# A change to a kernel

A Trainium2 kernel in raw Bass. Each change is traced through the code before it is run; then its result is given, and at the end why.

## The inputs

From the reference program:

~~~python
D_MODEL = 4096
BATCH = 1
SEQ = 256
DEPTH = 2
HEAD_DIM = 128
D_MIX = D_MODEL
BRANCH_WIDTH = D_MIX // 4
GLA_HEADS = BRANCH_WIDTH // HEAD_DIM
GLA_DK = HEAD_DIM // 2
GLA_DV = HEAD_DIM
GLA_RANK = 16
GLA_TAU = 16.0
GLA_CHUNK = 64
SWA_HEADS = BRANCH_WIDTH // HEAD_DIM
SWA_KV_HEADS = SWA_HEADS // 4
SWA_GROUP = SWA_HEADS // SWA_KV_HEADS
SWA_WINDOW = 128
DIFF_HEADS = BRANCH_WIDTH // HEAD_DIM
DIFF_DQK = HEAD_DIM // 2
DIFF_DV = HEAD_DIM
Q_BLOCK = 128
LRU_WIDTH = BRANCH_WIDTH
LRU_BLOCKS = BRANCH_WIDTH // HEAD_DIM
LRU_BLOCK_DIM = LRU_WIDTH // LRU_BLOCKS
LRU_C = 8.0
CONV_WIDTH = 4
NORM_EPS = 1e-6
IN_SPLITS = (
    GLA_HEADS * GLA_DK, GLA_HEADS * GLA_DK, GLA_HEADS * GLA_DV, GLA_RANK,
    SWA_HEADS * HEAD_DIM, SWA_KV_HEADS * HEAD_DIM, SWA_KV_HEADS * HEAD_DIM,
    DIFF_HEADS * 2 * DIFF_DQK, DIFF_HEADS * 2 * DIFF_DQK, DIFF_HEADS * DIFF_DV,
    LRU_WIDTH, D_MIX,
)
D_IN = sum(IN_SPLITS)
kernel_name = 'hybrid_parallel_heads_block'
~~~

The reference program's inputs, by name, type and shape:

~~~text
x: float32 [1, 256, 4096]
norm_w: float32 [2, 4096]
w_in: float32 [2, 4096, 11792]
w_out: float32 [2, 4096, 4096]
gla_w_up: float32 [2, 16, 512]
gla_b_up: float32 [2, 512]
gla_norm_w: float32 [2, 128]
swa_q_norm: float32 [2, 128]
swa_k_norm: float32 [2, 128]
swa_sinks: float32 [2, 8]
diff_q_norm: float32 [2, 64]
diff_k_norm: float32 [2, 64]
diff_lq1: float32 [2, 64]
diff_lk1: float32 [2, 64]
diff_lq2: float32 [2, 64]
diff_lk2: float32 [2, 64]
diff_out_norm: float32 [2, 128]
lru_conv_w: float32 [2, 4, 1024]
lru_conv_b: float32 [2, 1024]
lru_w_r: float32 [2, 8, 128, 128]
lru_b_r: float32 [2, 1024]
lru_w_i: float32 [2, 8, 128, 128]
lru_b_i: float32 [2, 1024]
lru_lambda: float32 [2, 1024]
~~~

## The kernel

This version passes the check below. Parts that the changes do not touch are left out, as marked.

~~~python
import math
from contextlib import ExitStack
import concourse.bass as bass
from concourse import mybir
F32 = mybir.dt.float32
F32R = mybir.dt.float32r
ALU = mybir.AluOpType
ACT = mybir.ActivationFunctionType
AX = mybir.AxisListType
P = 128
def hybrid_trunk(nc, x, norm_w, w_in, w_out, gla_w_up, gla_b_up, gla_norm_w,
                 swa_q_norm, swa_k_norm, swa_sinks, diff_q_norm, diff_k_norm,
                 diff_lq1, diff_lk1, diff_lq2, diff_lk2, diff_out_norm,
                 lru_conv_w, lru_conv_b, lru_w_r, lru_b_r, lru_w_i, lru_b_i, lru_lambda, out):
    DEPTH, D, D_IN = w_in.shape
    SEQ = x.shape[1]
    T = SEQ // P
    KT = D // P
    NC = 512
    KG = 2
    NG = KT // KG
    RAW = HI = 6
    RANK = gla_w_up.shape[1]
    AR = 2 * RANK
    BW = D // 4
# ... lines 26 to 29 left out
    TAU = 16.0
# ... lines 31 to 37 left out
    assert C_GATE + D == D_IN
    J_GQ, J_GK, J_GV, J_SQ, J_RX, J_KV, J_DQ, J_DK, J_DV, J_GATE, J_OUT, CHUNKS = \
# ... lines 40 to 46 stand in the diff
    LATE = (4, 5, 6, 9, 10, 11, 12, 13, 14)
    DIFF_PE = ({0: "turn", 1: "scores", 5: "wT", 6: "o"}, {7: "turn", 8: "scores", 12: "wT", 13: "o"})
# ... lines 49 to 58 stand in the diff
    X_ORDER = (6, 7, 8, 0, 1, 2, 3, 4, 5, 9, 10, 11, 12, 13, 14, 15)
    Q_NORM, Q_LRU, Q_SQ, Q_SK, Q_DQ, Q_DK, Q_LAM, Q_YS, Q_SINK, Q_SLOPE, NQ = \
        0, 32, 104, 105, 106, 107, 108, 112, 144, 152, 160
    ctx = ExitStack()
    with ctx:
        def sb(name, shape, dt=F32):
            return ctx.enter_context(nc.sbuf_tensor(name, shape, dt))
        def sem(name):
# ... lines 67 to 72 stand in the diff
        W_AT = -(-nc.sbuf_base // 32) * 32
        w_raw = sb("w_raw", [P, RAW, KG, NC])
        w_lo = nc.alloc_sbuf_tensor_at("w_lo", [P, RAW, KG, NC], F32R, offset=W_AT)
        w_hi = sb("w_hi", [P, HI, KG, NC], F32R)
        stage = sb("stage", [P, T, NC])
        wa = sb("wa", [P, KT, AR], F32R)
# ... lines 79 to 83 left out
        rstd = sb("rstd", [P, T])
# ... lines 85 to 89 left out
        Y = YB[:, 0:6 * BW].rearrange("p (t n) -> p t n", t=T)
# ... lines 91 to 112 left out
        g_aT = cut(2688, 256)
# ... lines 114 to 133 left out
        d_sm = small[:, 32:64]
# ... lines 135 to 140 stand in the diff
        b_raw = YB[:, 5120:6656].rearrange("p (m n) -> p m n", m=3)
        A_raw = nc.alloc_sbuf_tensor_at("act_raw", [P, KT, 2, SEQ], F32, offset=A_AT)
        main = [ctx.enter_context(nc.psum_tensor(f"main{t}", [P, NC], F32)) for t in range(T)]
        M = [ctx.enter_context(nc.psum_tensor(f"mixer{k}", [P, NC], F32)) for k in range(6)]
        norm_in, rows_in = sem("norm_in"), sem("rows_in")
        consts, consts_dve, zeros_ready = sem("consts"), sem("consts_dve"), sem("zeros_ready")
        norm_turned, norm_ready = sem("norm_turned"), sem("norm_ready")
        par_turned, par_chain, par_exp_in, par_exp = sem("par_turned"), sem("par_chain"), sem("par_exp_in"), sem("par_exp")
        w_landed = [sem(f"w_landed{s}") for s in range(RAW)]
        w_hi_ready, w_lo_ready, w_used = sem("w_hi_ready"), sem("w_lo_ready"), sem("w_used")
        a_hi, a_lo = sem("act_hi_ready"), sem("act_lo_ready")
        main0_ready, main_free = sem("main0_ready"), sem("main_free")
        wa_landed, wa_hi_ready, wa_lo_ready = sem("wa_landed"), sem("wa_hi_ready"), sem("wa_lo_ready")
        gate_mult, gate_T, gate_F = sem("gate_mult"), sem("gate_turned"), sem("gate_ready")
        gla_zero = sem("gla_zero")
        rx_out, rx_T, rx_F = sem("rx_out"), sem("rx_turned"), sem("rx_copied")
        a_sum, a_copied, a_ready, a_up = sem("a_summed"), sem("a_copied"), sem("a_ready"), sem("a_up")
        rs_wide, aT_step, up_zero = sem("rstd_wide"), sem("aT_step"), sem("up_zero")
        G = {n: sem("gla_" + n) for n in
             "logit e l1 g b exps dec turned k ksturned ks U S AT ATcopied ATmasked o sq ssq rstd y".split()}
        S = {n: sem("swa_" + n) for n in
             "sq ssq rstd qn turned qT scores s max neg p sink den rden pT pTc o y".split()}
        K = {n: sem("swak_" + n) for n in "ssq rstd kn turned kT".split()}
        L = {n: sem("lru_" + n) for n in
             "w_landed c0 c1 c2 xc gates r i t a ln1 d ix sf u h".split()}
        DF = {n: sem("diff_" + n) for n in
              "ssq sqk rstd qkn turned qkT scores s max neg p rp coef w0 w wT wTc o osq orstd y".split()}
        x_in = [sem(f"x_in{i}") for i in range(9)]
        x_T, x_F = sem("x_turned"), sem("x_copied")
        x_sq_dve, x_sq_act = sem("x_squared_dve"), sem("x_squared_act")
        x_loaded, x_added, x_stored = [sem(f"x_loaded{q}") for q in range(2)], sem("x_added"), sem("x_stored")
        end_stored = sem("end_stored")
        rs_sum, rs_ready = sem("rs_sum"), sem("rs_ready")
        C = [[main[0], M[3]], [main[1], M[4]]]
# ... lines 175 to 180 stand in the diff
        block = ctx.enter_context(nc.Block())
        X_PIECES = ((0, NC // 2), (NC // 2, NC // 2)) + tuple((i * NC, NC) for i in range(1, 8))
        def piece_of(q):
            return q if q < 2 else q // 2 + 1
        def group(layer, j, g):
            return (layer * CHUNKS + j) * NG + g
        def evacuated(layer, j):
            return (layer * CHUNKS + j + 1) * T
        def split_at(layer, stage_of, g):
# ... lines 190 to 207 stand in the diff
            return F[:, k * SEQ + t * P:k * SEQ + (t + 1) * P]
        @block.sync
# ... lines 210 to 220 stand in the diff
                    sp.wait_ge(w_used, n - RAW + 1)
                sp.dma_start(w_raw[:, n % RAW, :, :], src.rearrange("(k p) n -> p k n", p=P)
                             ).then_inc(w_landed[n % RAW], 16)
            def x_piece(i):
                base, size = X_PIECES[i]
                cols = slice(base, base + size)
# ... lines 227 to 235 left out
            x_piece(4)
# ... lines 237 to 243 stand in the diff
                        if n >= 4:
                            weights(layer, j, g)
                for c in range(PAIRS):
                    for s in range(2 * NG):
                        weights(layer, J_OUT + 2 * c, s)
            f = DEPTH * PAIRS - 1
            for b in range(2):
                for t in range(T):
                    sp.wait_ge(x_added, f * 4 + 2 * b + t + 1)
                    col = D - 2 * NC + b * NC
# ... lines 254 to 258 left out
        def _(pool):
            pool.memset(ident[:, :], 0.0).then_inc(consts, 1)
            pool.wait_ge(consts, 1)
            pool.affine_select(out=ident[:, :], in_=ident[:, :], compare_op=ALU.not_equal, fill=1.0,
                               base=0, pattern=[[-1, P]], channel_multiplier=1).then_inc(consts, 1)
# ... lines 264 to 272 left out
            pool.affine_select(out=dist[:, 0:P], in_=dist[:, 0:P], compare_op=ALU.is_ge, fill=MASKED,
                               base=0, pattern=[[-1, P]], channel_multiplier=1).then_inc(consts, 1)
# ... lines 275 to 294 left out
            def load_x(layer, c):
# ... lines 296 to 303 left out
                src = x if layer == 0 else out
# ... lines 305 to 314 left out
            def rows(dst, src):
# ... lines 316 to 346 left out
        def _(act):
            def split_hi(layer, stage_of, g):
# ... lines 349 to 356 left out
                base = Q_YS if stage_of else Q_NORM
                for k in range(KG * g, KG * g + KG):
                    ins = act.activation(A[:, k, 0, :], F[:, k * SEQ:(k + 1) * SEQ], ACT.Copy,
                                         scale=par[:, layer, base + k:base + k + 1])
                ins.then_inc(a_hi, 1)
            def split_input_hi(q):
                act.wait_ge(x_T, q + 1)
                for k in range(KG):
                    kt = KG * q + k
                    ins = act.activation(A[:, kt, 0, :], M[2 + q % 4][:, k * SEQ:(k + 1) * SEQ], ACT.Copy,
                                         scale=par[:, 0, Q_NORM + kt:Q_NORM + kt + 1])
                ins.then_inc(a_hi, 1)
            def hi(layer, j, g):
                n = group(layer, j, g)
                act.wait_ge(w_landed[n % RAW], 16 * (n // RAW + 1))
                if n >= HI:
                    act.wait_ge(w_used, n - HI + 1)
                act.activation(w_hi[:, n % HI, :, :], w_raw[:, n % RAW, :, :],
                               ACT.Copy).then_inc(w_hi_ready, 1)
# ... lines 376 to 382 stand in the diff
            def rsqrt(dst, src, n, done, u):
                act.activation(dst, src, ACT.Ln, scale=1.0 / n, bias=eps[:, :]).then_inc(done, 1)
                act.wait_ge(done, 2 * u - 1)
                act.activation(dst, dst, ACT.Exp, scale=-0.5).then_inc(done, 1)
            def gla(u, g):
                if g == 2:
# ... lines 389 to 391 left out
                    act.activation(g_e, g_e, ACT.Exp, scale=-1.0).then_inc(G["e"], 1)
                    act.wait_ge(G["e"], u * 2 + 2)
                    act.activation(g_l1, g_e, ACT.Ln, bias=one[:, :]).then_inc(G["l1"], 1)
                if g == 4:
# ... lines 396 to 399 left out
                    for c in range(2 * T):
                        ins = act.activation(g_es[:, c * DK:(c + 1) * DK], g_b[:, c * DK:(c + 1) * DK], ACT.Exp,
                                             scale=-1.0 / TAU, bias=g_end[:, c:c + 1])
# ... lines 403 to 462 left out
            def diff(layer, head, s):
                u = layer * 8 + head
                col = 2 * BW + head * P
# ... lines 466 to 481 left out
                if s == "out":
# ... lines 483 to 490 left out
                    for t in range(T):
                        ins = act.activation(Y[:, t, col:col + P], M[4][:, t * P:(t + 1) * P], ACT.Copy,
                                             scale=small[:, 28 + t:29 + t])
                    ins.then_inc(DF["y"], 1)
            def hi_out(layer, c, s):
                n = pair_group(layer, c, s)
                act.wait_ge(w_landed[n % RAW], 16 * (n // RAW + 1))
                act.wait_ge(w_used, n - HI + 1)
                fast = is_fast(s) and s % 2
                if fast:
                    u = fast_number(layer, c, ORDER[s // 2])
                    act.wait_ge(b_sum, 3 * u + 1)
                act.activation(w_hi[:, n % HI, :, :], w_raw[:, n % RAW, :, :], ACT.Copy).then_inc(w_hi_ready, 1)
                if fast:
# ... lines 505 to 510 stand in the diff
            def difference_hi(layer, r):
                k = KG * FAST[r]
                act.wait_ge(s_sum, summed(layer, r, "difference"))
                act.activation(A[:, k, 0, P:2 * P], A_raw[:, k, 1, P:2 * P], ACT.Copy,
                               scale=y_scale(layer, k)).then_inc(s_hi, 1)
            def gate_out(layer, i, g, hooks=(8, 10)):
                if g in hooks and i < 6:
                    half = hooks.index(g)
                    act.wait_ge(gate_T, layer * 16 + i * 2 + half + 1)
                    base = i * 1024 + half * 512
                    act.activation(F[:, base:base + 512], M[5][:, :], ACT.Copy).then_inc(gate_F, 1)
# ... lines 522 to 533 left out
            def copy_x(f, h):
                act.wait_ge(x_T, NG + f * 4 + h + 1)
                base = f % PAIRS * 2048 + h * 512
# ... lines 537 to 552 left out
            def next_chunk(layer, g):
# ... lines 554 to 563 left out
                if g == 12:
                    act.wait_ge(rs_sum, layer + 1)
                    rsqrt(rstd[:, :], small[:, 30:32], D, rs_ready, layer + 1)
            def project(layer, j, t):
                done = j - 1
                if done == J_GQ:
                    if t == 0:
                        act.wait_ge(rs_ready, 2 * (layer + 1))
# ... lines 572 to 580 stand in the diff
                elif done in J_RX:
                    i = J_RX.index(done)
                    if t == 0 and i:
                        act.wait_ge(rx_T, layer * 4 + 2)
                    elif t == 0 and layer:
                        act.wait_ge(gate_T, layer * 16)
                    evacuate(layer, done, t, stage, ACT.Copy)
                    if t:
                        act.wait_ge(main_free, evacuated(layer, done))
                        act.sem_inc(rx_out, 1)
                elif done == J_KV:
                    evacuate(layer, done, t, skv, ACT.Copy)
                elif done < J_DK:
                    base = (done - J_DQ) * NC + 2 * BW
                    evacuate(layer, done, t, Y[:, :, base:base + NC], ACT.Copy)
                elif done < J_DV:
                    base = (done - J_DK) * NC
                    evacuate(layer, done, t, dk[:, :, base:base + NC], ACT.Copy)
                elif done < J_GATE:
                    base = (done - J_DV) * NC
                    evacuate(layer, done, t, dv[:, :, base:base + NC], ACT.Copy)
                else:
                    if t == 0:
                        act.preload_act_table_set("silu_and_others")
                        if done > J_GATE:
                            act.wait_ge(gate_T, layer * 16 + (done - J_GATE) * 2)
                        else:
                            act.wait_ge(rx_T, layer * 4 + 4)
                    evacuate(layer, done, t, stage, ACT.Silu)
                    if t:
                        act.preload_act_table_set("natural_log_exp_and_others")
            act.dma_start(MIX[0:64, 0:128], norm_w.rearrange("l (k p) -> (l k) p", p=P)).then_inc(norm_in, 16)
            act.preload_act_table_set("natural_log_exp_and_others")
            act.wait_ge(norm_ready, 1)
            split_input_hi(0)
# ... lines 616 to 627 stand in the diff
                        if j == 0 and layer == 0:
                            first_chunk(g)
                        if j == 0 and layer:
                            next_chunk(layer, g)
                        if j == 1 and layer == 0 and g in (7, 9):
                            act.wait_ge(par_exp_in, 1 if g == 7 else 2)
                            if g == 7:
# ... lines 635 to 646 stand in the diff
                            swa_keys(layer, g)
                        if j == J_RX[0] + 2 and g == 2:
                            copy_rx(layer, 0, 0, 4)
                            copy_rx(layer, 0, 1, 5)
                        if j == J_RX[1] + 1 and g in (6, 13):
                            copy_rx(layer, 1, (6, 13).index(g), 4)
# ... lines 653 to 688 left out
        def _(dve):
            def split_lo(layer, stage_of, g):
                dve.wait_ge(a_hi, split_at(layer, stage_of, g if stage_of else X_ORDER.index(g)))
                base = Q_YS if stage_of else Q_NORM
# ... lines 693 to 711 left out
            def lo_out(layer, c, s):
                n = pair_group(layer, c, s)
                fast = is_fast(s)
                u = fast_number(layer, c, ORDER[s // 2]) if fast else 0
                raw = w_raw[:, n % RAW, :, :]
                if fast and s % 2 == 0:
                    for q in (n, n + 1):
                        dve.wait_ge(w_landed[q % RAW], 16 * (q // RAW + 1))
                    second = w_raw[:, (n + 1) % RAW, :, :]
                    dve.tensor_tensor(second[:, 0, :], second[:, 0, :], raw[:, 0, :], ALU.subtract).then_inc(b_sum, 1)
                    dve.wait_ge(b_sum, 3 * u + 1)
                    dve.wait_ge(b_used, u)
                    dve.tensor_tensor(b_raw[:, 0, :], second[:, 0, :], second[:, 1, :], ALU.subtract).then_inc(b_sum, 1)
                    dve.wait_ge(b_sum, 3 * u + 2)
                    dve.tensor_tensor(b_raw[:, 1:3, :], raw, b_raw[:, 0:1, :].to_broadcast([P, 2, NC]),
                                      ALU.add).then_inc(b_sum, 1)
                    dve.wait_ge(b_sum, 3 * u + 3)
                dve.wait_ge(w_hi_ready, n + 1)
                dve.tensor_tensor(w_lo[:, n % RAW, :, :], raw, w_hi[:, n % HI, :, :].bitcast(F32),
                                  ALU.subtract).then_inc(w_lo_ready, 1)
# ... lines 732 to 737 stand in the diff
                p0, p1 = y_scale(layer, k), y_scale(layer, k + 1)
                dve.wait_ge(gate_F, layer * 16 + FAST[r] + 1)
                dve.tensor_scalar(S[:, 2, :], y_T(k + 1, 1), p1, None, ALU.mult).then_inc(s_sum, 1)
                for q, (m, src, scale, m1, op) in enumerate(((0, y_T(k, 1), p0, 2, ALU.add), (1, y_T(k, 0), p0, 0, ALU.subtract),
                                                             (2, y_T(k + 1, 0), p1, 1, ALU.add))):
                    dve.wait_ge(s_sum, summed(layer, r, q + 1))
                    dve.scalar_tensor_tensor(out=S[:, m, :], in0=src, scalar=scale, in1=S[:, m1, :],
                                             op0=ALU.mult, op1=op).then_inc(s_sum, 1)
            def sums_lo(layer, r):
                dve.wait_ge(s_hi, sums_split(layer, r))
                dve.tensor_tensor(A_S[:, r, 1, :, :], S_raw[:, r, :, :], A_S[:, r, 0, :, :].bitcast(F32),
                                  ALU.subtract).then_inc(s_ready, 1)
            def difference(layer, r):
                k = KG * FAST[r]
                dve.wait_ge(a_lo, split_at(layer, 1, FAST[r]))
# ... lines 753 to 761 left out
            def gla(layer, i, g):
# ... lines 763 to 782 left out
                if g == 11:
                    dve.wait_ge(G["U"], u + 1)
                    dve.wait_ge(G["dec"], u + 1)
                    for k, (bank, off) in enumerate(((4, 0), (5, 0), (4, P))):
                        src = M[bank][:, off:off + P]
# ... lines 788 to 833 left out
            def swa(layer, i, g):
                u = layer * 8 + i
                col = i * P + BW
# ... lines 837 to 896 left out
            def gate_mult_h(layer, i, g, hooks=(7, 9)):
                if g in hooks and i >= 6:
                    half = hooks.index(g)
                    dve.wait_ge(gate_T, layer * 16 + i * 2 + half + 1)
                    base = i * 1024 + half * 512
# ... lines 902 to 905 left out
            def gate_mult_last(layer):
                for half, bank in enumerate((M[5], M[2])):
                    dve.wait_ge(gate_T, layer * 16 + 14 + half + 1)
                    base = 7 * 1024 + half * 512
# ... lines 910 to 913 left out
            def diff(layer, head, s):
# ... lines 915 to 946 left out
                if s == "w":
# ... lines 948 to 961 left out
                    dve.scalar_tensor_tensor(out=d_w[:, P:384], in0=d_p[:, 512:768], scalar=d_sm[:, 27:28],
                                             in1=d_w[:, P:384], op0=ALU.mult, op1=ALU.add).then_inc(DF["w"], 1)
# ... lines 964 to 966 left out
            def gate_mult_y(layer, i):
                dve.wait_ge(main_free, evacuated(layer, J_GATE + i))
                dve.tensor_tensor(stage[:, :, :], stage[:, :, :], Y[:, :, i * NC:(i + 1) * NC],
                                  ALU.mult).then_inc(gate_mult, 1)
            def x_at(f, t, b):
# ... lines 972 to 979 stand in the diff
                                                      (x_at(f, 0, 1), x_at(f, 0, 1), P5[:, :]), (p_sum, p_sum, P7[:, :]),
                                                      (x_at(f, 1, 0), x_at(f, 1, 0), p_sum), (x_at(f, 1, 1), x_at(f, 1, 1), p_sum))):
                    dve.wait_ge(p_added, done + q + 1)
                    dve.tensor_tensor(out_, in0, in1, ALU.add).then_inc(p_added, 1)
# ... lines 984 to 994 stand in the diff
                    dve.wait_ge(main_free, done + t + 1)
                    dve.sem_inc(x_added, 1)
            def x_rms(layer):
# ... lines 998 to 1000 left out
                dve.tensor_reduce(small[:, 30:32], ssq[:, :, :], AX.X, ALU.add).then_inc(rs_sum, 1)
            def widen_rstd(layer):
                if layer:
                    dve.wait_ge(x_stored, layer * PAIRS * 16)
                dve.memset(g_aT, 0.0).then_inc(aT_step, 1)
                dve.wait_ge(aT_step, layer * 2 + 1)
                dve.memset(g_aT[AR:AR + 1, :], 1.0)
                dve.wait_ge(rs_ready, 2 * (layer + 1))
                dve.tensor_copy(rstd_wide, rstd[:, :].unsqueeze(2).to_broadcast([P, T, AR])).then_inc(rs_wide, 1)
# ... lines 1010 to 1122 left out
            dve.wait_ge(norm_ready, 1)
            split_input_lo(0)
# ... lines 1125 to 1133 stand in the diff
                            first_chunk(g)
                        if j == 0 and layer:
# ... lines 1136 to 1150 stand in the diff
                            swa_keys(layer, g)
# ... lines 1152 to 1198 left out
        def _(pe):
            def mm(out_, lhsT, rhs, start, stop):
                return pe.matmul(out_, lhsT, rhs, start=start, stop=stop, skip_group_check=True)
            def chunk_group(layer, j, g):
# ... lines 1203 to 1209 stand in the diff
                    tt = slice(t * P, (t + 1) * P)
                    for k in range(KG):
                        kt = KG * g + k
                        mm(main[t][:, :], A[:, kt, 0, tt], hi[:, k, :], kt == 0, False)
                        mm(main[t][:, :], A[:, kt, 0, tt], lo[:, k, :], False, False)
                        ins = mm(main[t][:, :], A[:, kt, 1, tt], hi[:, k, :], False, kt == KT - 1)
                    if g == NG - 1 and t == 0:
                        ins.then_inc(main0_ready, 1)
                return ins
            def turn_input(q):
# ... lines 1220 to 1223 left out
                for k in range(KG):
                    for t in range(T):
                        c = KG * q + k
                        ins = pe.transpose(M[2 + q % 4][:, (2 * k + t) * P:(2 * k + t + 1) * P],
                                           x_in_sb[:, t, c * P:(c + 1) * P], ident[:, :])
# ... lines 1229 to 1235 stand in the diff
                        ins = pe.transpose(X_BANKS[h][:, (2 * k + t) * P:(2 * k + t + 1) * P],
                                           x_pair[f % 2][:, t, c * P:(c + 1) * P], ident[:, :])
                ins.then_inc(x_T, 1)
            def product(bank, a_hi_, a_lo_, b_hi_, b_lo_, first, last):
                mm(bank[:, :], a_hi_, b_hi_, first, False)
                mm(bank[:, :], a_hi_, b_lo_, False, False)
# ... lines 1242 to 1255 stand in the diff
                    for k in range(KG):
                        kt = KG * ORDER[pos] + k
                        ins = product(C[t][b], A[:, kt, 0, tt], A[:, kt, 1, tt], hi[:, k, :], lo[:, k, :],
                                      pos == 0 and k == 0, pos == NG - 1 and k == KG - 1)
                    if pos == NG - 1 and t == 0:
                        ins.then_inc(c_ready, 1)
# ... lines 1262 to 1268 stand in the diff
                u = fast_number(layer, c, g)
                first, last = pos == FIRST_FAST, pos == LAST_FAST
                k0, k1 = KG * g, KG * g + 1
                hi, lo = w_hi[:, n % HI, :, :], w_lo[:, n % RAW, :, :]
# ... lines 1273 to 1295 stand in the diff
                            False, False).then_inc(b_used, 1)
            def rank(layer):
                pe.wait_ge(rs_wide, layer + 1)
                if layer:
                    pe.wait_ge(x_F, layer * 16)
                for t in range(T):
                    mm(M[0][0:AR, t * P:(t + 1) * P], rstd_wide[:, t, :], ident[:, :], t == 0, True)
                pe.wait_ge(wa_lo_ready, layer + 1)
                for k in range(KT):
                    ins = mm(M[1][0:AR, :], wa[:, k, :], A[:, k, :, :].rearrange("p q n -> p (q n)"),
                             k == 0, k == KT - 1)
                ins.then_inc(a_sum, 1)
            def turn_rx(layer, i, half, bank):
                pe.wait_ge(rx_out, layer * 2 + i + 1)
                if i == 0:
                    pe.wait_ge(G["S"], (layer * 4 + J_RX[0] + 1 - J_GLA) * 3 + 3)
                else:
                    pe.wait_ge(rx_F, layer * 4 + 2 + half)
                for k in range(2):
                    for t in range(T):
                        c = 2 * half + k
                        ins = pe.transpose(M[bank][:, (2 * k + t) * P:(2 * k + t + 1) * P],
                                           stage[:, t, c * P:(c + 1) * P], ident[:, :])
# ... lines 1319 to 1325 stand in the diff
                u = layer * 4 + i
                vcol = i * 2 * P
# ... lines 1328 to 1333 stand in the diff
                                           ident[:, :])
# ... lines 1335 to 1463 left out
            turn_input(1)
# ... lines 1465 to 1471 stand in the diff
                            pe.wait_ge(a_lo, split_at(0, 0, g))
                        elif j == 0:
                            pe.wait_ge(a_lo, split_at(layer, 0, X_ORDER.index(g)))
                        chunk_group(layer, j, g).then_inc(w_used, 1)
                        if j == 0 and layer == 0 and g + 2 < NG:
                            turn_input(g + 2)
# ... lines 1478 to 1492 stand in the diff
                            turn_rx(layer, 0, 1, 5)
                        if j == J_RX[1] + 1 and g in (4, 10):
                            turn_rx(layer, 1, (4, 10).index(g), 4)
# ... lines 1496 to 1546 left out
~~~

## The check

Each version is built for the chip and then run in the instruction-level simulator with its race detector on. The run must end, and the outputs must be finite and agree with the reference within bounds. A version can fail by a data race, a semaphore race, a deadlock, NaN or inf, wrong values, a read of memory that it has not written, or a refusal by the build. The simulator fills memory that was never written with NaN and refuses most reads of bytes that still belong to an earlier tile. The race detector takes semaphore waits and drains, with what follows from them, as order. Queue order serves between TensorE's matmuls and transposes, except in the row-tile case below; on another engine it does not order a compute instruction's write after an earlier compute instruction's read, whatever the distance. It also counts as data races, when nothing orders them, two engines on one PSUM bank and 32-partition quadrant, reads included; two matmuls from different row tiles of one tiling mode into one bank and quadrant; and two Pool instructions in which different Q7 cores both read or both write the same 16 partitions, the cores being counted from each operand's start partition. A wait on an engine's compute instruction covers its earlier compute instructions. Most reads of SBUF or PSUM bytes last written under another tensor's name are refused, padding included.

## Change 1, to the kernel above

~~~diff
--- before.py
+++ after.py
@@ -40,7 +40,6 @@
         0, 1, 2, (4, 8), (5, 7), 6, 9, 11, 13, 15, 23, 31
     IN_COLS = ([i * NC for i in range(4)] + [C_SWA, C_RX, C_SWA + 2 * NC, C_RX + NC, C_SWA + NC]
                + [C_DIFF + i * NC for i in range(6)] + [C_GATE + i * NC for i in range(8)])
-    J_RANK = J_GV
     J_GLA, J_KEYS, J_SWA, J_DIFF = J_GV + 2, J_KV + 1, J_KV + 2, J_GATE + 1
     N_ROWS = 13 + 5 * DEPTH
     LEAVES = ((0, 1), (2, 2))
@@ -49,10 +48,12 @@
     DIFF_ACT = ({3: "turned", 6: "exp", 9: "out"}, {10: "turned", 12: "exp", 15: "out"})
     DIFF_DVE = ({4: "scores", 6: "w", 7: "wT"}, {11: "scores", 12: "w", 14: "wT"})
     PAIRS = (CHUNKS - J_OUT) // 2
+    VALUES = -1
     ORDER = (6, 7, 8, 0, 9, 1, 10, 2, 11, 3, 12, 4, 13, 5, 14, 15)
     FAST = (0, 1, 2, 3, 4, 5)
     NF = len(FAST)
     FIRST_FAST, LAST_FAST = 3, 13
+    X_SUMS = (4, 6, 8, 10, 12, 14)
     Y_SPLIT = {3: 9, 5: 10, 7: 11, 9: 12, 11: 13, 13: 14, 15: 15}
     X_SPLIT = {5: 6, 8: 7, 9: 8, 13: 0, 17: 1, 21: 2, 25: 3, 29: 4}
     X_LATER = {5: (9,), 6: (10,), 7: (11, 12), 8: (13,), 9: (14,), 10: (15,)}
@@ -67,6 +68,7 @@
             return ctx.enter_context(nc.semaphore(name))
         A_AT = -(-nc.sbuf_base // 32) * 32
         A = sb("act", [P, KT, 2, SEQ], F32R)
+        F_AT = -(-nc.sbuf_base // 32) * 32
         F = sb("act_T", [P, KT * SEQ])
         YB_AT = -(-nc.sbuf_base // 32) * 32
         YB = sb("mix_Y", [P, T * D])
@@ -135,6 +137,9 @@
         x_pair = [cut(q * 2048, 2048).rearrange("p (t n) -> p t n", t=T) for q in range(2)]
         x_sq, p_sum = stage[:, 1, :], stage[:, 0, :]
         A_S = nc.alloc_sbuf_tensor_at("sums", [P, NF, 2, 3, P], F32R, offset=YB_AT)
+        X_S = nc.alloc_sbuf_tensor_at("x_sums", [P, NF, 2, 4, P], F32R, offset=F_AT + 2048 * 4)
+        X_S_raw = F[:, 2048:2048 + NF * 1024].rearrange("p (r q m n) -> p r q m n", r=NF, q=2, m=4)[:, :, 1, :, :]
+        x_whole = YB[:, 4096:4608].rearrange("p (k n) -> p k n", k=2)
         b_lo = nc.alloc_sbuf_tensor_at("b_lo", [P, 3, NC], F32R, offset=YB_AT + 5120 * 4)
         b_hi = nc.alloc_sbuf_tensor_at("b_hi", [P, 3, NC], F32R, offset=YB_AT + 6656 * 4)
         S_raw = YB[:, 0:NF * 768].rearrange("p (r q m n) -> p r q m n", r=NF, q=2, m=3)[:, :, 1, :, :]
@@ -175,6 +180,7 @@
         P1, P5, P6, P7 = M[0], M[1], M[2], M[5]
         X_BANKS = (M[0], M[1], M[2], M[5])
         c_ready, p_done, p_added = sem("c_ready"), sem("p_done"), sem("p_added")
+        p_copied = sem("p_copied")
         s_sum, s_hi, s_ready = sem("s_summed"), sem("s_hi_ready"), sem("s_ready")
         b_sum = sem("b_summed")
         b_hi_ready, b_lo_ready, b_used = sem("b_hi_ready"), sem("b_lo_ready"), sem("b_used")
@@ -190,18 +196,30 @@
             return (layer * 2 + stage_of) * NG + g + 1
         LAST = DEPTH - 1
         def pair_group(layer, c, s):
-            return group(layer, J_OUT + 2 * c, s)
+            return group(layer, J_GV if c == VALUES else J_OUT + 2 * c, s)
+        def pair_number(layer, c):
+            return layer * (PAIRS + 1) + c + 1
         def fast_number(layer, c, g):
-            return (layer * PAIRS + c) * NF + FAST.index(g)
+            return pair_number(layer, c) * NF + FAST.index(g)
+        def shared_added(layer, c):
+            return layer * (5 + PAIRS * P_STEPS) + (5 + c * P_STEPS if c >= 0 else 0)
+        def whole_chunks(layer, j):
+            return layer * (J_OUT - 2) + (j + 1 if j < J_GV else j - 1)
         def is_fast(s):
             return ORDER[s // 2] in FAST
         def summed(layer, r, step):
-            return layer * 5 * NF + (4 * NF + r + 1 if step == "difference" else 4 * r + step)
+            return layer * 10 * NF + 5 * NF + (4 * NF + r + 1 if step == "difference" else 4 * r + step)
         def sums_split(layer, r):
-            return layer * 2 * NF + r + 1
+            return layer * 3 * NF + NF + r + 1
         def differences_split(layer, r):
-            return layer * 2 * NF + NF + r + 1
+            return layer * 3 * NF + 2 * NF + r + 1
+        def x_summed(layer, r, step):
+            return layer * 10 * NF + 5 * r + step
+        def x_sums_split(layer, r):
+            return layer * 3 * NF + r + 1
         P_STEPS = 8
+        def values(t, b):
+            return Y[:, t, b * NC:(b + 1) * NC]
         def y_scale(layer, k):
             return par[:, layer, Q_YS + k:Q_YS + k + 1]
         def y_T(k, t):
@@ -210,11 +228,13 @@
         def _(sp):
             def weights(layer, j, g):
                 n = group(layer, j, g)
+                paired = j == J_GV or j >= J_OUT
+                q = ORDER[g // 2] if paired else g
+                rows = slice(q * KG * P, (q + 1) * KG * P)
                 if j < J_OUT:
-                    rows = slice(g * KG * P, (g + 1) * KG * P)
-                    src = w_in[layer, rows, IN_COLS[j]:IN_COLS[j] + NC]
+                    col = IN_COLS[j + g % 2 if paired else j]
+                    src = w_in[layer, rows, col:col + NC]
                 else:
-                    rows = slice(ORDER[g // 2] * KG * P, (ORDER[g // 2] + 1) * KG * P)
                     col = (j - J_OUT + g % 2) * NC
                     src = w_out[layer, rows, col:col + NC]
                 if n >= RAW:
@@ -237,7 +257,7 @@
             weights(0, 0, 3)
             for layer in range(DEPTH):
                 for j in range(J_OUT):
-                    for g in range(NG):
+                    for g in range(0 if j == J_GV + 1 else 2 * NG if j == J_GV else NG):
                         n = group(layer, j, g)
                         if n in (5, 7, 9, 11):
                             x_piece((n + 5) // 2)
@@ -376,7 +396,7 @@
             def evacuate(layer, j, t, dst, func):
                 n = layer * CHUNKS + j
                 if t == 0:
-                    act.wait_ge(main0_ready, layer * J_OUT + j + 1)
+                    act.wait_ge(main0_ready, whole_chunks(layer, j))
                 else:
                     act.wait_ge(w_used, n * NG + NG)
                 act.activation(dst[:, t, :], main[t][:, :], func, scale=rstd[:, t:t + 1]).then_inc(main_free, 1)
@@ -505,6 +525,13 @@
                     act.wait_ge(b_sum, 3 * u + 3)
                     act.wait_ge(b_used, u)
                     act.activation(b_hi[:, :, :], b_raw, ACT.Copy).then_inc(b_hi_ready, 1)
+            def x_sums_hi(layer, r):
+                act.wait_ge(s_sum, x_summed(layer, r, 5))
+                act.activation(X_S[:, r, 0, :, :], X_S_raw[:, r, :, :], ACT.Copy).then_inc(s_hi, 1)
+            def copy_shared(layer):
+                act.wait_ge(p_done, pair_number(layer, VALUES) + 1)
+                for t, b in ((0, 1), (1, 0), (0, 0)):
+                    act.activation(values(t, b), P1[:, :], ACT.Copy, scale=rstd[:, t:t + 1]).then_inc(p_copied, 1)
             def sums_hi(layer, r):
                 act.wait_ge(s_sum, summed(layer, r, 4))
                 act.activation(A_S[:, r, 0, :, :], S_raw[:, r, :, :], ACT.Copy).then_inc(s_hi, 1)
@@ -572,9 +599,6 @@
                     evacuate(layer, done, t, gq, ACT.Copy)
                 elif done == J_GK:
                     evacuate(layer, done, t, gk, ACT.Copy)
-                elif done < J_GV + 2:
-                    base = (done - J_GV) * NC
-                    evacuate(layer, done, t, Y[:, :, base:base + NC], ACT.Copy)
                 elif done in J_SQ:
                     base = J_SQ.index(done) * NC + BW
                     evacuate(layer, done, t, Y[:, :, base:base + NC], ACT.Copy)
@@ -616,12 +640,21 @@
             hi(0, 0, 0)
             for layer in range(DEPTH):
                 for j in range(J_OUT):
-                    for g in range(NG):
+                    for s in range(2 * NG if j == J_GV else 0):
+                        hi_out(layer, VALUES, s)
+                        if s < T:
+                            project(layer, j, s)
+                        if s == 5:
+                            act.wait_ge(a_sum, layer + 1)
+                            act.activation(g_aT[0:AR, :], M[1][0:AR, 0:256], ACT.Copy).then_inc(a_copied, 1)
+                        if s == 2 * NG - 1:
+                            copy_shared(layer)
+                    for g in range(0 if j in (J_GV, J_GV + 1) else NG):
                         if layer or j:
                             hi(layer, j, g)
                         elif g < NG - 1:
                             hi(0, 0, g + 1)
-                        if 1 <= j and g in LEAVES[j in LATE]:
+                        if 1 <= j and j != J_GLA and g in LEAVES[j in LATE]:
                             for t in range(T):
                                 if g == LEAVES[j in LATE][t]:
                                     project(layer, j, t)
@@ -635,12 +668,11 @@
                                 act.activation(small[:, 0:4], small[:, 0:4], ACT.Exp).then_inc(par_exp, 1)
                             else:
                                 act.activation(cut(1600, 16), cut(1600, 16), ACT.Exp, scale=-1.0).then_inc(par_exp, 1)
-                        if j == J_RANK - 1 and g == 12:
+                        if j == J_GV - 1 and g in X_SUMS:
+                            x_sums_hi(layer, X_SUMS.index(g))
+                        if j == J_GV - 1 and g == 12:
                             act.wait_ge(wa_landed, layer * 16 + 16)
                             act.activation(wa[:, :, 0:RANK], wa_raw, ACT.Copy).then_inc(wa_hi_ready, 1)
-                        if j == J_RANK + 1 and g == 3:
-                            act.wait_ge(a_sum, layer + 1)
-                            act.activation(g_aT[0:AR, :], M[1][0:AR, 0:256], ACT.Copy).then_inc(a_copied, 1)
                         if J_GLA <= j < J_GLA + 4:
                             gla(layer * 4 + j - J_GLA, g)
                         if j == J_KEYS:
@@ -732,6 +764,40 @@
                 if fast and s % 2:
                     dve.wait_ge(b_hi_ready, u + 1)
                     dve.tensor_tensor(b_lo[:, :, :], b_raw, b_hi[:, :, :].bitcast(F32), ALU.subtract).then_inc(b_lo_ready, 1)
+            def x_sums(layer, r):
+                k = KG * FAST[r]
+                S = X_S_raw[:, r, :, :]
+                c = x_whole
+                if r:
+                    dve.wait_ge(s_sum, x_summed(layer, r, 0))
+                dve.tensor_tensor(c, A_raw[:, k:k + 2, 0, :], A_raw[:, k:k + 2, 1, :], ALU.add).then_inc(s_sum, 1)
+                c11, c21, c12, c22 = c[:, 0, 0:P], c[:, 0, P:2 * P], c[:, 1, 0:P], c[:, 1, P:2 * P]
+                for q, (m, a, b, op) in enumerate(((0, c21, c22, ALU.add), (1, c11, S[:, 0, :], ALU.subtract),
+                                                   (2, c12, S[:, 1, :], ALU.add), (3, c21, c11, ALU.subtract))):
+                    dve.wait_ge(s_sum, x_summed(layer, r, q + 1))
+                    dve.tensor_tensor(S[:, m, :], a, b, op).then_inc(s_sum, 1)
+            def x_sums_lo(layer, r):
+                dve.wait_ge(s_hi, x_sums_split(layer, r))
+                dve.tensor_tensor(X_S[:, r, 1, :, :], X_S_raw[:, r, :, :], X_S[:, r, 0, :, :].bitcast(F32),
+                                  ALU.subtract).then_inc(s_ready, 1)
+            def add_shared(layer):
+                done = shared_added(layer, VALUES)
+                dve.wait_ge(p_copied, layer * 3 + 3)
+                for q, (t, b, bank, src, prev) in enumerate(((0, 1, P6, 1, 0), (1, 0, P6, 0, 0), (0, 1, P5, 1, 1),
+                                                             (1, 0, P7, 0, 2), (1, 1, P5, 0, 4))):
+                    if prev:
+                        dve.wait_ge(p_added, done + prev)
+                    dve.scalar_tensor_tensor(out=values(t, b), in0=bank[:, :], scalar=rstd[:, t:t + 1], in1=values(t, src),
+                                             op0=ALU.mult, op1=ALU.add).then_inc(p_added, 1)
+            def add_values(layer, b):
+                dve.wait_ge(p_added, shared_added(layer, 0))
+                for t in range(T):
+                    if t == 0:
+                        dve.wait_ge(c_ready, pair_number(layer, VALUES) * 2 + b + 1)
+                    else:
+                        dve.wait_ge(w_used, pair_group(layer, VALUES, 2 * NG - 2 + b) + 1)
+                    dve.scalar_tensor_tensor(out=values(t, b), in0=C[t][b][:, :], scalar=rstd[:, t:t + 1], in1=values(t, b),
+                                             op0=ALU.mult, op1=ALU.add).then_inc(main_free, 1)
             def sums(layer, r):
                 k = KG * FAST[r]
                 S = S_raw[:, r, :, :]
@@ -972,8 +1038,8 @@
                 return x_pair[f % 2][:, t, b * NC:(b + 1) * NC]
             def add_fast(f):
                 dve.wait_ge(x_loaded[f % 2], f // 2 * 16 + 16)
-                dve.wait_ge(p_done, f + 1)
-                done = f * P_STEPS
+                dve.wait_ge(p_done, pair_number(*divmod(f, PAIRS)) + 1)
+                done = shared_added(*divmod(f, PAIRS))
                 dve.tensor_tensor(x_at(f, 0, 0), x_at(f, 0, 0), P1[:, :], ALU.add)
                 dve.tensor_copy(p_sum, P1[:, :]).then_inc(p_added, 1)
                 for q, (out_, in0, in1) in enumerate(((p_sum, p_sum, P6[:, :]), (x_at(f, 0, 1), x_at(f, 0, 1), p_sum),
@@ -984,11 +1050,11 @@
                 dve.wait_ge(p_added, done + 7)
                 dve.tensor_tensor(x_at(f, 1, 1), x_at(f, 1, 1), P5[:, :], ALU.add).then_inc(p_added, 1)
             def add_x(f, b):
-                dve.wait_ge(p_added, (f + 1) * P_STEPS)
+                dve.wait_ge(p_added, shared_added(*divmod(f, PAIRS)) + P_STEPS)
                 done = (f // PAIRS * CHUNKS + J_OUT + f % PAIRS * 2) * T + 2 * b
                 for t in range(T):
                     if t == 0:
-                        dve.wait_ge(c_ready, f * 2 + b + 1)
+                        dve.wait_ge(c_ready, pair_number(*divmod(f, PAIRS)) * 2 + b + 1)
                     else:
                         dve.wait_ge(w_used, pair_group(f // PAIRS, f % PAIRS, 2 * NG - 2 + b) + 1)
                     dve.tensor_tensor(x_at(f, t, b), x_at(f, t, b), C[t][b][:, :], ALU.add).then_inc(main_free, 1)
@@ -1125,9 +1191,26 @@
             lo(0, 0, 0)
             for layer in range(DEPTH):
                 for j in range(J_OUT):
-                    for g in range(NG):
+                    for s in range(2 * NG if j == J_GV else 0):
+                        lo_out(layer, VALUES, s)
+                        if s == 5:
+                            dve.wait_ge(a_copied, layer + 1)
+                            dve.tensor_tensor(g_aT[0:AR, :], g_aT[0:AR, :], M[1][0:AR, 256:512], ALU.add).then_inc(aT_step, 1)
+                            dve.wait_ge(aT_step, layer * 2 + 2)
+                            dve.tensor_tensor(g_aT[0:AR, :], g_aT[0:AR, :], M[0][0:AR, 0:256], ALU.mult).then_inc(a_ready, 1)
+                        if s == 2 * NG - 1:
+                            add_shared(layer)
+                    for g in range(0 if j in (J_GV, J_GV + 1) else NG):
                         if layer or j:
                             lo(layer, j, g)
+                        if j == J_GLA and g < 2:
+                            add_values(layer, g)
+                        if j == J_GLA and g == 2:
+                            dve.memset(F[:, 5888:6400], 0.0).then_inc(gla_zero, 1)
+                        if j == J_GV - 1 and g + 1 in X_SUMS:
+                            x_sums(layer, X_SUMS.index(g + 1))
+                        if j == J_GV - 1 and g - 1 in X_SUMS:
+                            x_sums_lo(layer, X_SUMS.index(g - 1))
                         elif g < NG - 1:
                             lo(0, 0, g + 1)
                         if j == 0 and layer == 0:
@@ -1136,15 +1219,8 @@
                             next_chunk(layer, g)
                         if j == 1 and layer == 0:
                             parameters(g)
-                        if j == J_RANK - 1 and g == 14:
+                        if j == J_GV - 1 and g == 14:
                             rank_lo(layer)
-                        if j == J_RANK + 1 and g == 4:
-                            dve.wait_ge(a_copied, layer + 1)
-                            dve.tensor_tensor(g_aT[0:AR, :], g_aT[0:AR, :], M[1][0:AR, 256:512], ALU.add).then_inc(aT_step, 1)
-                            dve.wait_ge(aT_step, layer * 2 + 2)
-                            dve.tensor_tensor(g_aT[0:AR, :], g_aT[0:AR, :], M[0][0:AR, 0:256], ALU.mult).then_inc(a_ready, 1)
-                        if j == J_GLA - 1 and g == 8:
-                            dve.memset(F[:, 5888:6400], 0.0).then_inc(gla_zero, 1)
                         if J_GLA <= j < J_GLA + 4:
                             gla(layer, j - J_GLA, g)
                         if j == J_KEYS:
@@ -1203,7 +1279,7 @@
                 n = group(layer, j, g)
                 hi, lo = w_hi[:, n % HI, :, :], w_lo[:, n % RAW, :, :]
                 for t in range(T):
-                    if g == 0 and j == 0 and layer:
+                    if g == 0 and (j == 0 and layer or j == J_GLA):
                         pe.wait_ge(main_free, n // NG * T - 4 + t + 1)
                     elif g == 0 and n:
                         pe.wait_ge(main_free, n // NG * T - T + t + 1)
@@ -1229,7 +1305,7 @@
                 ins.then_inc(x_T, 1)
             def turn_x(f, h):
                 pe.wait_ge(x_added, (f + 1) * 4)
-                pe.wait_ge(p_added, (f + 1) * P_STEPS)
+                pe.wait_ge(p_added, shared_added(*divmod(f, PAIRS)) + P_STEPS)
                 for k in range(2):
                     for t in range(T):
                         c = 2 * h + k
@@ -1242,14 +1318,15 @@
                 return mm(bank[:, :], a_lo_, b_hi_, False, last)
             def slot(layer, c, s):
                 n = pair_group(layer, c, s)
-                f = layer * PAIRS + c
                 pos, b = divmod(s, 2)
                 hi, lo = w_hi[:, n % HI, :, :], w_lo[:, n % RAW, :, :]
                 for t in range(T):
-                    if pos == 0 and c:
+                    if pos == 0 and c > 0:
                         pe.wait_ge(main_free, n // NG * T - 4 + 2 * b + t + 1)
                     elif pos == 0 and b == 0:
                         pe.wait_ge(main_free, n // NG * T - T + t + 1)
+                    elif pos == 0 and c == VALUES:
+                        pe.wait_ge(s_ready, x_sums_split(layer, NF - 1))
                     elif pos == 0:
                         pe.wait_ge(DF["y"], layer * 8 + 8)
                     tt = slice(t * P, (t + 1) * P)
@@ -1262,7 +1339,6 @@
                 return ins
             def fast_slot(layer, c, s):
                 n = pair_group(layer, c, s)
-                f = layer * PAIRS + c
                 pos, b = divmod(s, 2)
                 g = ORDER[pos]
                 r = FAST.index(g)
@@ -1273,23 +1349,28 @@
                 t0, t1 = slice(0, P), slice(P, 2 * P)
                 if b == 0:
                     if first:
-                        pe.wait_ge(p_added, f * P_STEPS)
-                        if c == 0:
+                        pe.wait_ge(p_added, shared_added(layer, c))
+                        if c == VALUES:
+                            pe.wait_ge(a_ready, layer + 1)
+                        elif c == 0:
                             pe.wait_ge(gate_F, layer * 16 + 16)
                         elif layer < LAST:
-                            pe.wait_ge(x_F, f * 4)
+                            pe.wait_ge(x_F, (layer * PAIRS + c) * 4)
                     product(P1, A[:, k0, 0, t0], A[:, k0, 1, t0], hi[:, 0, :], lo[:, 0, :], first, last)
                     product(C[0][0], A[:, k1, 0, t0], A[:, k1, 1, t0], hi[:, 1, :], lo[:, 1, :],
                             False, False).then_inc(w_used, 1)
                 else:
                     if c == 0:
                         pe.wait_ge(s_ready, differences_split(layer, r))
-                    S = [[A_S[:, r, q, m, :] for q in range(2)] for m in range(3)]
+                    if c == VALUES:
+                        S = [[X_S[:, r, q, m, :] for q in range(2)] for m in range(4)]
+                    else:
+                        S = [[A_S[:, r, q, m, :] for q in range(2)] for m in range(3)] + [[A[:, k0, q, t1] for q in range(2)]]
                     product(C[0][1], S[2][0], S[2][1], hi[:, 1, :], lo[:, 1, :], False, False)
                     product(P5, S[0][0], S[0][1], hi[:, 0, :], lo[:, 0, :], first, last).then_inc(w_used, 1)
                     pe.wait_ge(b_lo_ready, u + 1)
                     product(P6, S[1][0], S[1][1], b_hi[:, 0, :], b_lo[:, 0, :], first, last)
-                    ins = product(P7, A[:, k0, 0, t1], A[:, k0, 1, t1], b_hi[:, 1, :], b_lo[:, 1, :], first, last)
+                    ins = product(P7, S[3][0], S[3][1], b_hi[:, 1, :], b_lo[:, 1, :], first, last)
                     if last:
                         ins.then_inc(p_done, 1)
                     product(C[1][0], A[:, k1, 0, t1], A[:, k1, 1, t1], b_hi[:, 2, :], b_lo[:, 2, :],
@@ -1319,7 +1400,7 @@
                 ins.then_inc(rx_T, 1)
             def gla_logits(layer, i):
                 if i == 0:
-                    pe.wait_ge(a_ready, layer + 1)
+                    pe.wait_ge(p_added, shared_added(layer, 0))
                     pe.wait_ge(a_up, layer * 48 + 48)
                 mm(M[0][:, 0:256], g_wup[:, i * P:(i + 1) * P], g_aT, True, True).then_inc(G["logit"], 1)
             def gla(layer, i, g):
@@ -1328,6 +1409,8 @@
                 if g == 2:
                     if u:
                         pe.wait_ge(G["y"], u)
+                    if i == 0:
+                        pe.wait_ge(main_free, evacuated(layer, J_GV + 1))
                     for t in range(T):
                         pe.transpose(M[3][:, t * P:(t + 1) * P], gq[:, t, i * P:(i + 1) * P], ident[:, :])
                         ins = pe.transpose(M[3][:, 256 + t * P:256 + (t + 1) * P], gk[:, t, i * P:(i + 1) * P],
@@ -1465,7 +1548,15 @@
             idle_products(4)
             for layer in range(DEPTH):
                 for j in range(J_OUT):
-                    for g in range(NG):
+                    for s in range(2 * NG if j == J_GV else 0):
+                        pe.wait_ge(w_lo_ready, pair_group(layer, VALUES, s) + 1)
+                        if is_fast(s):
+                            fast_slot(layer, VALUES, s)
+                        else:
+                            slot(layer, VALUES, s).then_inc(w_used, 1)
+                        if s == 1:
+                            rank(layer)
+                    for g in range(0 if j in (J_GV, J_GV + 1) else NG):
                         n = group(layer, j, g)
                         pe.wait_ge(w_lo_ready, n + 1)
                         if j == 0 and layer == 0:
@@ -1478,15 +1569,15 @@
                         if j == 0 and layer and g in (1, 2):
                             turn_x(layer * PAIRS - 1, 2 * g - 2)
                             turn_x(layer * PAIRS - 1, 2 * g - 1)
-                        if j == J_RANK and g == NG - 1:
-                            rank(layer)
                         if j == 1 and layer == 0 and g == 0:
                             pe.wait_ge(rows_in, N_ROWS * 16)
                             pe.transpose(M[2][:, 0:P], MIX[:, 0:P], ident[:, :])
                             pe.transpose(M[3][:, 0:76], MIX[0:76, P:2 * P], ident[0:76, 0:76]).then_inc(par_turned, 1)
                         if J_GLA <= j < J_GLA + 4:
                             gla(layer, j - J_GLA, g)
-                        if J_GLA - 1 <= j < J_GLA + 3 and g == 14:
+                        if j == J_GLA and g == 0:
+                            gla_logits(layer, 0)
+                        if J_GLA <= j < J_GLA + 3 and g == 14:
                             gla_logits(layer, j - J_GLA + 1)
                         if j == J_RX[0] + 1 and g == 14:
                             turn_rx(layer, 0, 0, 4)
~~~

### Trace

1. Hunks in order.
- Constants: `J_RANK` removed, `VALUES = -1` and `X_SUMS = (4, 6, 8, 10, 12, 14)` added.
- SBUF: `F_AT`; `X_S` over F from element 2048; `X_S_raw` as a view of F; `x_whole` in YB 4096:4608.
- Semaphore: `p_copied`. Helpers: `pair_number`, `shared_added`, `whole_chunks`, `x_summed`, `x_sums_split`; `summed` and the two split counts shift.
- SP: chunks J_GV and J_GV+1 become 32 paired slots.
- ACT: `evacuate` threshold, `x_sums_hi`, `copy_shared`, removal of the J_GV evacuation, new 32-slot loop, moved `a_copied` copy.
- DVE: `x_sums`, `x_sums_lo`, `add_shared`, `add_values`, `add_fast`/`add_x` counts, new 32-slot loop, insertions in the per-group loop.
- PE: `main_free` thresholds, `slot`/`fast_slot` with `X_S`, moved `rank` and `gla_logits`.

2. Weight numbering. `pair_group(layer, VALUES, s)` is `group(layer, J_GV, s)`, so s = 0..31 covers groups 32 to 63 of layer 0, the 32 groups of J_GV and J_GV+1. SP issues `2 * NG` loads at J_GV and none at J_GV+1. ACT, DVE and PE are meant to loop the same way. The column uses `IN_COLS[j + g % 2]`, so even slots fetch chunk 2 and odd slots chunk 3. The numbering is consistent.

3. `whole_chunks`. The passing threshold was `layer * J_OUT + j + 1`. Two chunks no longer increment `main0_ready`, so a layer contributes J_OUT - 2 = 21. For j = 4 in layer 0 the new value is 3: chunks 0, 1 and 4. That count closes.

4. `s_sum`. `x_sums` increments once for c and four times for the sums, five per r, 30 per layer. The older steps add 30. The new `summed` base `10 * NF` = 60 per layer plus 30 matches. `s_hi` and `s_ready` gain six per layer, and 18 = `3 * NF` matches.

5. `p_added`. `add_shared` increments five times, and `add_fast` advances by eight per pair. `shared_added(0, 0)` = 5 and `shared_added(0, -1)` = 0. Inside `add_shared`, the P6 add to (1,0) is number 2 and the P5 add to (0,1) is number 3. The P7 add, `(1, 0, P7, 0, 2)`, waits for 2, and the last add waits for 4. These match the increments.

6. The DVE per-group loop needs its branches read literally. Before, the pair was `if layer or j:` / `lo(layer, j, g)` / `elif g < NG - 1:` / `lo(0, 0, g + 1)`. The diff inserts four `if` statements between `lo(layer, j, g)` and that `elif`. Which `if` owns the `elif` now? It follows `if j == J_GV - 1 and g - 1 in X_SUMS:`, so it belongs to that one.

7. Trips. Layer 0, j = 0, g = 0..14: no insertion fires, the `elif` runs, and `lo(0, 0, g + 1)` is issued as before. Layer 0, j = 1, g = 0: `lo(0, 1, 0)` runs for group 16, slot 4; then g - 1 = -1 is not in X_SUMS, 0 < 15, and `lo(0, 0, 1)` is issued a second time. At j = 1, g = 5, 7, 9, 11, 13 the sums branch replaces it; g = 15 skips it. For j = 4 and later, g = 0..14 each issue it again, in both layers. Did the passing code issue these? No: `layer or j` was true there.

8. What the extra `lo(0, 0, 1)` touches. The body of `lo` is left out. Its call in the passing prologue and the printed twin `lo_out` support that it subtracts the high half from `w_raw` into `w_lo` for group n and advances `w_lo_ready`. With n = 1 it addresses slot 1 of `w_raw`, `w_hi` and `w_lo`. `w_lo` sits at `offset=W_AT`, the same bytes as `w_raw`. The ring has six slots, so group 13 last used slot 1 and group 19 is its next tenant.

9. Is the extra call ordered with those tenants? Any waits computed from n = 1 were satisfied long before. The preceding `lo` of group 16 needs `w_hi_ready` at 17; `hi` of group 16 waits `w_used` for 16 - 6 + 1 = 11. That `w_used` wait alone proves groups 0 to 10 consumed. PE's reads of slot 1 for group 13 finish at `w_used` 14. The SP load of group 19 into slot 1 waits for `w_used` 14 and has no wait on DVE's extra access. So DVE's read and write are unordered against the DMA of group 19. The Trainium skill's architecture page says the engines run in parallel and synchronise only through semaphores. This is a race on SBUF.

10. Further effects. If the extra call increments `w_lo_ready`, PE's `pe.wait_ge(w_lo_ready, n + 1)` is satisfied one group early per extra call, so PE may read `w_lo` before the true split. The extra read of `w_raw` could also meet bytes last written as `w_lo`, a refused read, if group 19 has not landed. That depends on timing; the unordered accesses do not.

11. `x_sums` reads `A_raw[:, k:k + 2, 0, :]`, while ACT writes the high half as `A[:, k, 0, :]`, a different tensor name. By the check a read under `act_raw` of bytes last written as `act` would be refused. Its first trip is j = 1, g = 3, where g + 1 = 4. That is later than the extra `lo` at g = 0.

12. Remaining places. `add_values` increments `main_free` four times at J_GLA, g = 0 and 1; PE waits `n // NG * T - 4 + t + 1` at j = J_GLA, which is 5 and 6 for n = 64, the passing backlog of the last whole chunk. The new `gla` wait on `evacuated(layer, J_GV + 1)` = 8 covers the value evacuations. These close.

13. Forecast. The captured `elif` is certain in the emitted program and strikes first, in the second chunk of layer 0: DVE revisits a live weight slot without a wait on the load. A data race is the likeliest first report; a refused read through `w_raw` or `A_raw` is the nearest rival.

Verdict before the run: it fails with a data race (chance of passing: 2 in 100).

### Result

The version failed with a data race.

~~~text
RaceCondition: Single-core race (core 0)
READ(w_raw) without proper synchronization with prior op WRITE(w_raw) that updates w_landed1 to 64, but this READ only waited on w_landed1 >= 48. The prior op is SDMA packets on HWDGE queue of SP (qSPDynamicHW) engines 0,1,2,3,4,5,6,7,8,9,10,11,12,13,14,15 (#28 on engine 0).
Prior Instruction I-100 :  SP DMACopy wait:S[w_used]>=14 out=[dt.float32@w_raw_set+1024:[[6144, 128], [512, 2], [1, 512]]] in=[dt.float32@in_w_in_set+9056768:[[11792, 128], [1509376, 2], [1, 512]]] queue=qSPDynamicHW mode=Copy oob_is_err=True cce_op=AluOpType.bypass single_packet=False ant_dge_precooked=True  update:S[w_landed1]+=16
Current Instruction I-7220 : DVE TensorTensor wait:S[w_hi_ready]>=2 out=[dt.float32r@w_lo_49_set+1024:[[6144, 128], [1, 1024]]] in=[dt.float32@w_raw_set+1024:[[6144, 128], [1, 1024]], dt.float32@w_hi_set+1024:[[6144, 128], [1, 1024]]] op=AluOpType.subtract  update:S[w_lo_ready]++1
~~~

## Trying a fix

Steps 6 to 9 found it: I-7220 is `lo(0, 0, 1)`, waiting `w_hi_ready` 2, while I-100 reloads slot 1 and takes `w_landed1` to 64. The `elif` must return to `if layer or j:`. Step 11's alias, `A_raw` reading bytes written as `A`, is mended through `A`.

~~~diff
--- before.py
+++ after.py
@@ -771,5 +771,6 @@
                 if r:
                     dve.wait_ge(s_sum, x_summed(layer, r, 0))
-                dve.tensor_tensor(c, A_raw[:, k:k + 2, 0, :], A_raw[:, k:k + 2, 1, :], ALU.add).then_inc(s_sum, 1)
+                dve.tensor_tensor(c, A[:, k:k + 2, 0, :].bitcast(F32), A[:, k:k + 2, 1, :].bitcast(F32),
+                                  ALU.add).then_inc(s_sum, 1)
                 c11, c21, c12, c22 = c[:, 0, 0:P], c[:, 0, P:2 * P], c[:, 1, 0:P], c[:, 1, P:2 * P]
                 for q, (m, a, b, op) in enumerate(((0, c21, c22, ALU.add), (1, c11, S[:, 0, :], ALU.subtract),
@@ -1204,4 +1205,6 @@
                         if layer or j:
                             lo(layer, j, g)
+                        elif g < NG - 1:
+                            lo(0, 0, g + 1)
                         if j == J_GLA and g < 2:
                             add_values(layer, g)
@@ -1212,6 +1215,4 @@
                         if j == J_GV - 1 and g - 1 in X_SUMS:
                             x_sums_lo(layer, X_SUMS.index(g - 1))
-                        elif g < NG - 1:
-                            lo(0, 0, g + 1)
                         if j == 0 and layer == 0:
                             first_chunk(g)
~~~

`lo(0, 0, g + 1)` is again issued only in layer 0, chunk 0, so each weight group is split once and `w_lo_ready` counts groups. The bitcast reads the same bytes under the name that wrote them. The printed counts of `s_sum`, `p_added`, `main_free` and `c_ready` close. The remaining risk is a left-out tenant of F or YB that `X_S`, `x_whole`, `b_hi` or `b_lo` now overwrites too early; a pass is somewhat likelier. Chance of passing: 66 in 100.

The patched version passed the check.

The pass confirms the patch as a whole: it cures the fault, since the repeated splits are no longer issued, and it adds no wait and gives up no part of the change. The patched version was not run on a chip. No run tested the `A_raw` hunk alone, so that the old read would have been refused is not proven. The forecast's risk about left-out tenants of F and YB did not show.

## Why change 1 failed

The deciding rule comes from the check: semaphore waits and drains, with what follows from them, make order. Before the change the `elif` stood directly under `if layer or j:`, so `lo(0, 0, g + 1)` ran in layer 0, chunk 0 alone, when its waits still matched the slot's tenant.

A chip would be harmed (not run). Each extra call also adds to `w_lo_ready`, so PE's `pe.wait_ge(w_lo_ready, n + 1)` can pass before its split, and the extra write lands on the live `w_raw`/`w_lo` bytes.

The trace in hindsight. The forecast was right, and for the real cause: steps 6 to 9 found the captured `elif` and named group 19's load.

One reason is false. Step 12 calls 5 and 6 "the passing backlog of the last whole chunk"; chunk 1 gives 3 and 4, while 5 and 6 come from `add_values` with b = 0, on `main[0]` and `main[1]`. The waits still hold.

Step 8 rested on the left-out body of `lo`; I-7220 confirms the subtraction and the `w_lo_ready` increment.

Step 11's second fault, the `A_raw` read, was not reached, so its refusal was not shown by a run. The patched version lacks it: it reads both halves through `A` with `.bitcast(F32)`.

To carry over. When a change inserts `if` statements between an `if` and its `elif`, find which `if` the `elif` now follows and run the first trips where the old condition was true; an extra call into a slot ring carries stale wait counts.
